# A change to a kernel

A Trainium2 kernel in raw Bass. Each change is traced through the code before it is run; then its result is given, and at the end why.

## The inputs

From the reference program:

~~~python
D_MODEL = 1024
BATCH = 1
SEQ = 1024
DEPTH = 1
MIX_WIDTH = D_MODEL
RWKV_WIDTH = MIX_WIDTH // 2
RWKV_HEAD_DIM = 64
RWKV_HEADS = RWKV_WIDTH // RWKV_HEAD_DIM
RWKV_DECAY_LORA = 64
RWKV_AAA_LORA = 64
RWKV_GATE_LORA = 128
RWKV_GN_EPS = 64e-5
GLA_WIDTH = MIX_WIDTH - RWKV_WIDTH
GLA_HEADS = 4
GLA_DV = GLA_WIDTH // GLA_HEADS
GLA_DK = GLA_DV // 2
GLA_KEY_WIDTH = GLA_HEADS * GLA_DK
GLA_GATE_LORA = 16
GLA_GATE_TEMP = 16.0
GLA_CHUNK = 64
CONV_WIDTH = 3
PLE_DIM = 256
D_FF = -(-8 * D_MODEL // (3 * 256)) * 256
NORM_EPS = 1e-6
RWKV_SPLITS = (RWKV_WIDTH, 2 * RWKV_WIDTH, 3 * RWKV_WIDTH,
               3 * RWKV_WIDTH + 2 * RWKV_DECAY_LORA,
               3 * RWKV_WIDTH + 2 * RWKV_DECAY_LORA + RWKV_AAA_LORA)
RWKV_IN_WIDTH = RWKV_SPLITS[-1] + RWKV_GATE_LORA
GLA_SPLITS = (2 * GLA_KEY_WIDTH + GLA_WIDTH, 2 * GLA_KEY_WIDTH + 2 * GLA_WIDTH)
GLA_IN_WIDTH = GLA_SPLITS[-1] + 2 * GLA_GATE_LORA
IN_WIDTH = RWKV_IN_WIDTH + GLA_IN_WIDTH
GRID_W = 64
def setup_inputs(seed=0):
    out = dict(first_inputs(seed))
    for name, value in second_inputs(seed + 1).items():
        if name != "x":
            out[name + "_2"] = value
    return out
def setup_inputs(seed=0):
    import zlib
    import numpy as np
    out = dict(_drawn_inputs(seed))
    spreads = {}
    factors = {'rwkv_ln_b': 5.857,
     'gla_a_up': 3.0,
     'ple_gate_b': 8.0,
     'ctx_2': 6.264,
     'c_ctx_2': 3.003,
     'b_ada_2': 3.407,
     'norm1_g_2': 8.0,
     'norm2_g_2': 22.074,
     'dw_bias_2': 36.919,
     'conv_ln_g_2': 51.803,
     'conv_ln_b_2': 47.371,
     'rpb_2': 25.1,
     'final_g_2': 21.769}
    for name, (base, spread) in spreads.items():
        noise = np.random.default_rng([zlib.crc32(name.encode()), seed]).standard_normal(out[name].shape)
        drawn = base * np.exp(spread * noise) if base else spread * noise
        out[name] = __import__('jax').numpy.asarray(drawn.astype(out[name].dtype))
    for name, factor in factors.items():
        out[name] = (out[name] * factor).astype(out[name].dtype)
    return out
~~~

## The kernel

This version passes the check below. Parts that the changes do not touch are left out, as marked.

~~~python
import math
from contextlib import ExitStack
import numpy as np
import concourse.bass as bass
from concourse import mybir
F32 = mybir.dt.float32
F32R = mybir.dt.float32r
ALU = mybir.AluOpType
ACTF = mybir.ActivationFunctionType
AX = mybir.AxisListType
PART = 128
TOK = 1024
# ... lines 13 to 21 left out
NSUB = 16
# ... lines 23 to 86 left out
    inv = (np.float32(10000.0) ** (-np.arange(n, dtype=f) / n)).astype(f)
    tok = np.arange(TOK)
    ch = np.arange(64)
    p = np.where((ch < 32)[:, None], (tok // GRID)[None, :], (tok % GRID)[None, :]).astype(f)
    ang = (p * inv[ch % n][:, None]).astype(f)
    sign = np.where((ch % 32) < 16, -1.0, 1.0).astype(f)[:, None]
    c["rope_cos"] = np.tile(np.cos(ang), (2, 1)).astype(f)
    c["rope_sin"] = np.tile(np.sin(ang) * sign, (2, 1)).astype(f)
    c["swap"] = (s == (q ^ 16)).astype(f)
    cs = np.clip(np.arange(GRID) - WIN_C // 2, 0, GRID - WIN_C)
    inside = (np.arange(GRID)[None, :] >= cs[:, None]) & (np.arange(GRID)[None, :] < cs[:, None] + WIN_C)
    c["col_mask"] = np.tile(np.where(inside, 0.0, NEG).astype(f), (2, 1))
    return c
class Count:
    real = False
    def __init__(self, nc, name, step):
        self.sem, self.step, self.n, self.at = nc.alloc_semaphore(name), step, 0, {}
    def one(self, *name):
        self.n += 1
        if name:
            self.at[name] = self.n
        return self.sem, self.step
    def __getitem__(self, name):
        return self, self.at[name if isinstance(name, tuple) else (name,)] if self.real else 0
    def now(self):
        return self, self.n
class Mute:
    def __getattr__(self, name):
        return self
    def __call__(self, *a, **k):
        return self
class Engine(Count):
    def __init__(self, nc, name, eng):
        super().__init__(nc, name, 1)
        self.queue, self.e, self.seen = eng, Mute(), {}
    def wait_ge(self, *marks):
        for counter, n in marks:
            if counter.real and n > self.seen.get(counter, 0):
                self.seen[counter] = n
                self.e.wait_ge(counter.sem, n * counter.step)
    @property
    def c(self):
        self.wait_ge((self, self.n))
        return self.e
def two(x):
    return x.rearrange("p (h t) -> p h t", h=2)
def half(h):
    return slice(h * HALF, (h + 1) * HALF)
def blk(n):
    return slice(n * PART, (n + 1) * PART)
def rep(ap, n):
    return ap.unsqueeze(1).to_broadcast([ap.shape[0], n] + list(ap.shape[1:]))
def rep_mid(ap, n):
    return ap.unsqueeze(2).to_broadcast([ap.shape[0], ap.shape[1], n, ap.shape[2]])
def rep_last(ap, n):
    return ap.to_broadcast([ap.shape[0], ap.shape[1], n])
H01 = [slice(0, 64), slice(64, 128)]
class Columns:
    def __init__(self):
        self.rows, self.at, self.n = [], {}, 0
    def add(self, name, ap2d):
        self.at[name] = self.n
        r = 0
        while r < ap2d.shape[0]:
            k = min(ap2d.shape[0] - r, PART - self.n % PART)
            self.rows.append((self.n, k, ap2d[r:r + k, :]))
            self.n += k
            r += k
class Kernel:
    def __init__(self, nc, ins, out):
        self.nc, self.i, self.out = nc, ins, out
        self.counters = []
        self.pe = self.engine("pe", nc.tensor)
        self.act = self.engine("act", nc.scalar)
        self.dve = self.engine("dve", nc.vector)
        self.pool = self.engine("pool", nc.gpsimd)
        self.sp = self.engine("sp", nc.sync)
        self.engines = (self.pe, self.act, self.dve, self.pool, self.sp)
        self.t_misc, self.t_h, self.t_st, self.t_in = (self.transfer(n) for n in ("t_misc", "t_h", "t_st", "t_in"))
        self.t_n, self.t_z, self.t_keep = (self.transfer(n) for n in ("t_n", "t_z", "t_keep"))
# ... lines 167 to 172 stand in the diff
        self.t_d = [self.transfer(f"t_d{n}") for n in range(2)]
        self.t_out = [self.transfer(f"t_out{n}") for n in range(2)]
        self.ps = nc.alloc_psum_tensor("ps", [PART, 8, HALF], F32)
        self.room, self.made, self.also = 0, 0, {}
        self.dram = {}
        for n, shape in (("h", (NBLK, PART, D)), ("rows", (4, D)), ("la", (NBLK, PART, 512)), ("sg", (2, NBLK + 1, PART, RW)), ("lo", (3, PART, TOK)),
                         ("nd", (2, LANES, PART, CH)), ("zd", (2, 8, 4, 2, 2, 16, 16)), ("v", (PART, 4, TOK)), ("y_gla", (PART, 4, TOK)),
                         ("rpb", (HEADS, RPB_R, GRID, PART))):
            self.dram[n] = nc.dram_tensor(f"{n}_dram", shape, F32, kind="Internal").ap()
    def engine(self, name, queue):
        e = Engine(self.nc, name, queue)
        self.counters.append(e)
        return e
    def transfer(self, name):
        t = Count(self.nc, name, 16)
        self.counters.append(t)
        return t
    def sb(self, name, shape, dt=F32):
        n = 4
        for s in shape[1:]:
            n *= s
        self.made += 1
        t = self.nc.alloc_sbuf_tensor_at(f"{name}_{self.made}", shape, dt, offset=self.base + self.room)
        self.room += -(-n // 32) * 32
        assert self.base + self.room <= self.nc.sbuf_usable_end, (name, self.room)
        return t
    def meet(self, me, name, *more):
        me.at["end", name] = me.n
        if more:
            self.also[name] = more
        me.wait_ge(*(other["end", name] for other in self.engines), *self.also.get(name, ()))
    def col(self, name, k=0, rows=PART):
        at = self.cols_at[name] + k
        return self.cols[0:rows, at:at + 1]
    def bank2(self, j, m=PART, w=HALF):
        return self.ps[0:m, 2 * (j % 2):2 * (j % 2) + 2, 0:w]
    def setup(self, stack):
        self.plan()
    def block1(self):
        self.programs(False)
    def block2(self):
        self.programs(True)
    def programs(self, real):
        Count.real = real
        for c in self.counters:
            c.n = 0
        for e in self.engines:
            e.seen = {}
            e.e = e.queue if real else Mute()
        for program in (self.sp_program, self.pe_program, self.act_program, self.dve_program, self.pool_program):
            program()
    def plan(self):
        i, sb = self.i, self.sb
        c = Columns()
        for n in ("norm_mix_pre", "norm_mix_post", "norm_ffn_pre", "norm_ffn_post", "norm_ple", "ple_gate_b",
                  "rwkv_a0", "rwkv_k_k", "rwkv_k_a", "rwkv_ln_w", "rwkv_ln_b", "norm1_g_2", "norm2_g_2",
                  "b_ada_2", "dw_bias_2", "conv_ln_g_2", "conv_ln_b_2"):
            c.add(n, i[n].rearrange("a (n p) -> (a n) p", p=PART))
        c.add("rwkv_r_k", i["rwkv_r_k"].rearrange("a (n two) p -> (a n) (two p)", two=2))
        mu = i["rwkv_mu"]
        c.add("mu", mu[:, 0:3 * RW + PART].rearrange("a (n p) -> (a n) p", p=PART))
        c.add("mu_g", mu[:, 1728:1856])
        c.add("mu_a", mu[:, 1664:1728])
        c.add("gla_norm", i["gla_norm"])
        c.add("conv", i["gla_conv"].rearrange("a w b (n p) -> (a w b n) p", p=PART))
        c.add("dw", i["dw_kernel_2"].rearrange("a w (n p) -> (a w n) p", p=PART))
        c.add("final_g", i["final_g_2"].rearrange("(n p) -> n p", p=PART))
        c.add("c_2", i["c_2"].rearrange("a (n p) -> (a n) p", p=PART))
        c.add("c_ctx", i["c_ctx_2"].rearrange("(n p) -> n p", p=PART))
        self.columns, self.cols_at, self.nt = c, c.at, -(-c.n // PART)
        self.base = -(-self.nc.sbuf_base // 32) * 32
        self.cols = sb("cols", [PART, self.nt * PART])
        self.ident, self.ones = sb("ident", [PART, PART]), sb("ones", [PART, PART])
        self.st = sb("small", [PART, 3, 64])
        self.mod, self.gain, self.cc = sb("mod", [PART, 48, 2]), sb("gain", [PART, 3, DC]), sb("cc", [PART, DC, 2])
        self.x_y, self.eps = sb("x_y", [PART, NBLK]), sb("eps", [PART, 1])
        r0 = self.room
        self.rows = sb("rows", [PART, self.nt, PART])
        self.room = self.r0 = r0
        self.plan_block1()
        self.plan_tail()
    def plan_block1(self):
# ... lines 255 to 285 left out
        self.g_VT = sb("g_VT", [PART, NSUB, 2, PART])
# ... lines 287 to 328 left out
        self.ZZ, self.ZZ2 = [sb("s_ZZ", [PART, 4, 2, 2, CH]) for k in range(2)], sb("s_ZZ2", [PART, LANES, 2, CH])
# ... lines 330 to 336 left out
        self.VT = sb("s_VT", [PART, NSUB, 4, CH])
# ... lines 338 to 475 left out
        sp, w = self.sp, blocks[j]
# ... lines 477 to 487 left out
    def split_low(self, eng, tag, ring, blocks, j):
        n = blocks[j].shape[0] // PART * blocks[j].shape[1]
        eng.wait_ge(self.act[tag, "wh", j])
        if j >= 2:
            eng.wait_ge(self.pe[tag, j - 2])
        eng.e.tensor_tensor(ring[2][j % 2][:, 0:n], ring[0][j % 2][:, 0:n], ring[1][j % 2][:, 0:n].bitcast(F32), ALU.subtract) \
            .then_inc(*eng.one(tag, "wl", j))
# ... lines 495 to 556 left out
        sp = self.sp
# ... lines 558 to 616 left out
    def gla_in_sp(self):
        sp, i, blocks = self.sp, self.i, self.gla_blocks()
# ... lines 619 to 636 left out
        sp.e.dma_start(self.dram["rpb"].rearrange("h r q c -> (h r) q c"), rep(self.rp[:], GRID)).then_inc(*self.t_h.one("rpb"))
# ... lines 638 to 640 left out
        sp.e.dma_start(self.dram["la"].rearrange("n p c -> p n c"), self.g_la[:]).then_inc(*self.t_misc.one("la"))
# ... lines 642 to 650 left out
        after = {(j, 1): (lambda t=j - 2: decays(t)) for j in range(2, 6)}
        after[0, 1] = lambda: self.over_pe("x", NBLK, self.x_w[0][:].rearrange("p a b -> p (a b)"))
# ... lines 653 to 745 left out
    def gla_scan_sp(self):
        sp, i, la = self.sp, self.i, self.dram["la"]
# ... lines 748 to 760 left out
    def gla_chunk(u):
        return (u, NSUB - 1 - u)
# ... lines 763 to 781 left out
    def gla_scan_pe(self):
# ... lines 783 to 792 left out
        for u in range(-2, NSUB):
            n, g = u + 1, u + 2
            if g < NSUB:
                self.gla_sums_pe(g, 0)
            if 0 <= n < NSUB:
                self.gla_scores_pe(n, 0)
            if g < NSUB:
                self.gla_sums_pe(g, 1)
            if u >= 0:
# ... lines 802 to 812 left out
                for d in range(2) if u + 1 < NSUB else ():
# ... lines 814 to 818 left out
            if 0 <= n < NSUB:
# ... lines 820 to 846 left out
    def gla_scan_act(self):
# ... lines 848 to 866 left out
        for u in range(-2, NSUB):
            n, g = u + 1, u + 2
            if 0 <= u < NSUB - 1:
# ... lines 870 to 874 left out
            if g < NSUB:
                exps(g, 0)
            if 0 <= n < NSUB:
                keys(n, 0)
            if g < NSUB:
# ... lines 880 to 884 left out
            if 0 <= n < NSUB:
# ... lines 886 to 893 left out
    def gla_scan_dve(self):
# ... lines 895 to 911 left out
        for u in range(-2, NSUB):
# ... lines 913 to 915 left out
            if 0 <= n < NSUB:
                scores(n, 0)
            for d in range(2) if g < NSUB else ():
# ... lines 919 to 924 left out
            if 0 <= u < NSUB - 1:
# ... lines 926 to 928 left out
            if u >= NBLK:
                dve.wait_ge(pe["g_oo", u], act["g_o", NSUB - 1 - u])
# ... lines 931 to 977 left out
    def rwkv_in_sp(self):
        sp, blocks = self.sp, self.rwkv_blocks()
# ... lines 980 to 982 left out
        sp.e.dma_start(self.dram["y_gla"], self.g_o[:]).then_inc(*self.t_keep.one("y_gla"))
# ... lines 984 to 986 left out
        sp.e.dma_start(self.dram["lo"][0], self.r_wlo[:]).then_inc(*self.t_st.one())
        sp.e.dma_start(self.dram["lo"][1, 0:CH], self.r_alo[:]).then_inc(*self.t_st.one())
        sp.e.dma_start(self.dram["lo"][2], self.r_sglo[:]).then_inc(*self.t_st.one("lo"))
# ... lines 990 to 994 left out
        after = {(j, 1): (lambda g=g: self.ada_sum_pe(g)) for g, j in zip(range(4, 11), (3, 5, 6, 8, 10, 11, 13))}
        after[0, 1] = lambda: self.over_pe("xr", NBLK, self.r_sh[1][:])
# ... lines 997 to 1041 left out
    def rwkv_prep_sp(self):
        sp, i, sg = self.sp, self.i, self.dram["sg"]
        sp.e.dma_start(self.dram["v"], self.rkv[:, 8:12, :]).then_inc(*self.t_keep.one("v"))
        sp.wait_ge(self.dve["mod_rows"])
        sp.e.dma_start(self.dram["rows"].rearrange("r (c p) -> c r p", p=PART), self.mod_rows[:].rearrange("c (r p) -> c r p", p=PART)) \
            .then_inc(*self.t_b[0].one("rows"))
        for dst, src in ((self.r_wlo2[:], self.dram["lo"][0]), (self.r_alo2[:], self.dram["lo"][1, 0:CH]), (self.r_hsel[:], i["k_head_sel"]),
# ... lines 1049 to 1073 left out
        for c in range(4):
            pe.wait_ge(self.dve["kk_sq", c])
            self.token_sums_pe((self.r_t1, self.r_t2)[c % 2][:], self.r_hsel[:], 16 * c, NBLK, "kk_sums", c)
        for c in range(4):
            if c:
                pe.wait_ge(self.dve["kk", c - 1])
            self.over_pe("kk%d" % c, NBLK, self.r_t2)
            if c:
                pe.wait_ge(self.act["av", c - 1])
            for h in range(2):
                mm = pe.e.matmul(ps[:, h, :], self.r_aup[:, blk(c)], self.r_alo2[:, half(h)], start=True, stop=True)
            mm.then_inc(*pe.one("av", c))
        self.meet(pe, "rwkv_prep")
    def rwkv_prep_act(self):
        act = self.act
        for n in range(NBLK):
            act.wait_ge(self.dve["sg", n])
            act.e.activation(self.r_sg[:, n % 2], self.r_sg[:, n % 2], ACTF.Sigmoid).then_inc(*act.one("sg", n))
        self.rsqrt_act("kk", 64)
        for c in range(4):
            act.wait_ge(self.pe["av", c])
            if c:
                act.wait_ge(self.dve["bb", c - 1])
            act.e.activation(two(self.r_a[:]), self.ps[:, 0:2, :], ACTF.Sigmoid, bias=self.col("rwkv_a0", c)).then_inc(*act.one("av", c))
        self.meet(act, "rwkv_prep")
    def rwkv_prep_dve(self):
        dve, kb = self.dve, self.A
        dve.e.memset(self.r_wup[:], 0.0).then_inc(*dve.one("wup0"))
        dve.wait_ge(self.pe["mod_rows"])
        dve.e.tensor_copy(self.mod_rows[:], self.ps[0:DC, 5, :]).then_inc(*dve.one("mod_rows"))
        dve.wait_ge(self.t_misc["r_small"])
        for n in range(NBLK):
            b = n % 2
            dve.wait_ge(self.pe["sg", n])
            if n >= 2:
                dve.wait_ge(self.t_st["sg", n - 1])
            dve.e.tensor_tensor(self.r_sg[:, b], self.ps[:, 2 * b:2 * b + 2, :], self.r_w0[:], ALU.add).then_inc(*dve.one("sg", n))
        ka = self.cols_at["rwkv_k_a"]
        dve.e.tensor_scalar(self.r_omka[:], self.cols[:, ka:ka + 4], -1.0, 1.0, ALU.mult, ALU.add).then_inc(*dve.one())
        for c in range(4):
            kk, k, t = kb[:, c, :], self.rkv[:, 4 + c, :], (self.r_t1, self.r_t2)[c % 2]
            dve.c.tensor_scalar(kk, k, self.col("rwkv_k_k", c), None, ALU.mult).then_inc(*dve.one())
            if c >= 2:
                dve.wait_ge(self.pe["kk_sums", c - 2])
            dve.c.tensor_tensor(t[:], kk, kk, ALU.mult).then_inc(*dve.one("kk_sq", c))
        self.rsqrt_dve("kk", 64, [self.pe["kk_sums", 3]], ALU.max, 1e-24)
        for c in range(4):
            kk, bb, k = kb[:, c, :], kb[:, 4 + c, :], self.rkv[:, 4 + c, :]
            self.over_dve("kk%d" % c, self.st[:, 1, 16 * c:16 * c + 16].rearrange("p (b h) -> p b h", h=2), self.r_t2)
            dve.wait_ge(self.pe["kk%d" % c, "over"])
            dve.c.tensor_tensor(two(kk), two(kk), self.ps[:, 6:8, :], ALU.mult).then_inc(*dve.one("kk", c))
            dve.wait_ge(self.act["av", c])
            dve.c.tensor_tensor(bb, kk, self.r_a[:], ALU.mult).then_inc(*dve.one())
            dve.c.tensor_scalar(self.r_t1[:], self.r_a[:], self.col("rwkv_k_a", c), self.r_omka[:, c:c + 1], ALU.mult, ALU.add).then_inc(*dve.one("bb", c))
            dve.c.tensor_tensor(k, k, self.r_t1[:], ALU.mult).then_inc(*dve.one())
        self.meet(dve, "rwkv_prep")
    def rwkv_scan_sp(self):
        sp, i, sg, pe, dve = self.sp, self.i, self.dram["sg"], self.pe, self.dve
        for t, n in ((self.tri[:].rearrange("p a b -> p (a b)"), i["k_tri"]), (self.gram_mask[:].rearrange("p a b c -> p (a b c)"), i["k_gram_mask"]),
                     (self.lev_mask[:].rearrange("p a b c -> p (a b c)"), i["k_lev_mask"][:, 4 * 2 * CH:]), (self.eye[:], i["k_stack_eye"]),
                     (self.eye16[:].rearrange("p d b c -> p (d b c)"), i["k_eye16"])):
            sp.e.dma_start(t, n).then_inc(*self.t_misc.one("r_const"))
        self.meet(sp, "rwkv_const", self.t_misc["r_const"])
        nd, zd = self.dram["nd"], self.dram["zd"]
        sp.e.dma_start(self.sig[:], sg[:, 0].rearrange("d p c -> p d c")).then_inc(*self.t_in.one("sig", 0))
        for n in range(NSUB):
            if n % 2 == 0 and n // 2 + 1 < NBLK:
                t = n // 2 + 1
                sp.wait_ge(pe["cum", t - 1, 1])
                sp.e.dma_start(self.sig[:], sg[:, t].rearrange("d p c -> p d c")).then_inc(*self.t_in.one("sig", t))
            sp.wait_ge(dve["nm", n, 1])
            sp.e.dma_start(nd[n % 2].rearrange("l p c -> p l c"), self.NM[n % 3][:, :, 0, :]).then_inc(*self.t_n.one("out", n))
            sp.wait_ge(self.t_n["out", n])
            for k in range(8):
                for d in range(2):
                    sp.e.dma_start(self.N16[4 * k:4 * k + 4, d], nd[n % 2, 4 * d:4 * d + 4, 16 * k:16 * k + 16, 16 * (k % 4):16 * (k % 4) + 16]) \
                        .then_inc(*self.t_n.one("in", n))
            sp.wait_ge(dve["x16", n])
            sp.e.dma_start(zd[n % 2].rearrange("k x d w i c -> (k x) (d w i c)"), self.Z16[:].rearrange("p d w i c -> p (d w i c)")) \
                .then_inc(*self.t_z.one("out", n))
# ... lines 1154 to 1162 stand in the diff
    def fb(self, d, b):
        return self.ps[:, 4 * d + b, :].rearrange("p (l t) -> p l t", t=PART)
    def heads_pe(self, d, b, wide, at, terms, *name):
        pe = self.pe
        for x in range(4):
            for H in H01:
                for n, (lhsT, rhs) in enumerate(terms):
                    r, at_x = rhs(4 * d + x, H), x * wide + at
                    mm = pe.e.matmul(self.ps[H, 4 * d + b, at_x:at_x + r.shape[-1]], lhsT(4 * d + x, H), r, start=(n == 0), stop=(n == len(terms) - 1))
        mm.then_inc(*pe.one(*name))
    def cum_pe(self, t):
        pe = self.pe
        pe.wait_ge(self.t_in["sig", t])
        for d in range(2):
            for x in range(4):
                mm = pe.e.matmul(self.ps[:, 4 * d + 2 + x // 2, (x % 2) * 256:(x % 2) * 256 + 256], self.sig[:, d, blk(x)], self.tri[:, d, :],
                                 start=True, stop=True)
            mm.then_inc(*pe.one("cum", t, d))
    def rwkv_scan_pe(self):
        pe, act, dve, ps = self.pe, self.act, self.dve, self.ps
        self.meet(pe, "rwkv_const", self.t_misc["r_const"])
        for b in range(NSUB):
            for x in range(4):
                for H in H01:
                    tr = pe.e.matmul(ps[H, b // 2, (b % 2) * 256 + x * CH:(b % 2) * 256 + (x + 1) * CH], self.rkv[H, 8 + x, b * CH:(b + 1) * CH],
                                     self.eye[H, :], start=True, stop=True)
        tr.then_inc(*pe.one("VT"))
        pe.wait_ge(act["VT"])
        self.cum_pe(0)
        for u in range(-2, NSUB):
            n, m = u + 2, u + 1
            if u >= 0:
                tok = [w[0] // CH for w in self.gla_where(u // 2, u % 2)]
                S, XT, AR, BKT, MM, NM = self.S[u % 2], self.XT[u % 2], self.AR[u % 3], self.BKT[u % 3], self.MM[u % 3], self.NM[u % 3]
                v = lambda l, H: self.VT[H, tok[l // 4], l % 4, :]
                for d in range(2):
                    pe.wait_ge(dve["scaled", u, d])
                    if u % 2 == 0 and u // 2 + 1 < NBLK:
                        pe.wait_ge(act["Ei", u // 2 + 1, d])
                    elif u:
                        pe.wait_ge(act["U", u - 1, d])
                    self.heads_pe(d, 2, CH, 0, ((lambda l, H: MM[H, l, 0, :], v), (lambda l, H: AR[H, l, 0, :], lambda l, H: S[H, l, :])), "rh", u, d)
            if n < NSUB:
                AR_n = self.AR[n % 3]
                for w, name in ((0, "gb"), (1, "gk")):
                    for d in range(2):
                        pe.wait_ge(dve["pr", n, d])
                        if u >= 0:
                            pe.wait_ge(dve["xt", u, d])
                        elif u == -1:
                            pe.wait_ge(act["BKT", 0, d])
                        self.heads_pe(d, w, PART, 0, ((lambda l, H: self.BK[H, l, w, :], lambda l, H: AR_n[H, l].rearrange("p a b -> p (a b)")),), name, n, d)
            if u >= 0:
                for d in range(2):
                    pe.wait_ge(act["Rn", u, d], dve["xt", u, d])
                    self.heads_pe(d, 2, CH, 256, ((lambda l, H: XT[H, l, :], lambda l, H: self.Rn[H, l, :]),), "uu", u, d)
            if n < NSUB:
                for d in range(2):
                    pe.wait_ge(dve["nm", n, d])
                    for x in range(4):
                        for w in range(2):
                            for H in H01:
                                tr = pe.e.matmul(ps[H, 4 * d, x * PART + w * CH:x * PART + (w + 1) * CH], self.BK[H, 4 * d + x, w, :], self.eye[H, :],
                                                 start=True, stop=True)
                    tr.then_inc(*pe.one("tr", n, d))
            if u >= 0:
                for d in range(2):
                    pe.wait_ge(act["U", u, d])
                    if u:
                        pe.wait_ge(dve["y", u - 1, d])
# ... lines 1233 to 1239 stand in the diff
                    else:
                        pe.wait_ge(dve["xt", u, d])
                    self.heads_pe(d, 0, CH, 0, ((lambda l, H: NM_m[H, l, 0, :], lambda l, H: ZZ[H, l % 4, l // 4, 0, :]),), "p4", m, d)
            if u >= 0:
                for d in range(2):
                    pe.wait_ge(dve["S", u, d])
                    self.heads_pe(d, 3, CH, 0, ((lambda l, H: S[H, l, :], lambda l, H: AR[H, l, 1, :]), (v, lambda l, H: MM[H, l, 1, :]),
                                                (lambda l, H: self.U[H, l, :], lambda l, H: NM[H, l, 1, :])), "yy", u, d)
            if 0 <= m < NSUB:
                for d in range(2):
                    pe.wait_ge(dve["t4", m, d])
                    if n < NSUB:
                        pe.wait_ge(dve["mm", n, d])
                    for x in range(4):
                        for H in H01:
                            pe.e.matmul(ps[H, 4 * d + 1, x * PART:x * PART + CH], ZZ[H, x, d, 1, :], self.T[H, 4 * d + x, :], start=True, stop=True)
                            mm = pe.e.matmul(ps[H, 4 * d + 1, x * PART + CH:(x + 1) * PART], self.T[H, 4 * d + x, :], ZZ[H, x, d, 1, :],
                                             start=True, stop=True)
                    mm.then_inc(*pe.one("l4", m, d))
            if u % 2 and (u + 3) // 2 < NBLK:
                if u >= 0:
                    pe.wait_ge(act["U", u, 1], dve["y", u, 1])
                else:
                    pe.wait_ge(act["Ei", 0, 1])
                self.cum_pe((u + 3) // 2)
            if 0 <= m < NSUB:
                for d in range(2):
                    pe.wait_ge(dve["zz", m, d])
                    self.heads_pe(d, 0, CH, 0, ((lambda l, H: NM_m[H, l, 0, :], lambda l, H: ZZ2[H, l, 0, :]),), "p5", m, d)
                for d in range(2):
# ... lines 1270 to 1275 stand in the diff
        self.meet(act, "rwkv_const")
        act.wait_ge(pe["VT"])
        for b in range(8):
            act.e.activation(self.VT[:, 2 * b:2 * b + 2], ps[:, b, :].rearrange("p (b x c) -> p b x c", b=2, c=CH), ACTF.Copy).then_inc(*act.one("VT"))
        def exps(t):
            for d in range(2):
                cum = ps[:, 4 * d + 2:4 * d + 4, :].rearrange("p b (l x t) -> p (b l) x t", l=2, x=2)
                act.wait_ge(pe["cum", t, d])
                if t:
                    act.wait_ge(dve["pr", 2 * t - 1, d])
                act.e.activation(self.Ex[:, L[d]], cum[:, :, 1, :], ACTF.Exp).then_inc(*act.one())
                act.e.activation(self.En[:, L[d]], cum[:, :, 0, :], ACTF.Exp, scale=-1.0).then_inc(*act.one())
# ... lines 1288 to 1293 stand in the diff
                    act.e.activation(self.Rn[:, L[d]], self.hb(d, 2), ACTF.Copy, scale=-1.0).then_inc(*act.one("Rn", u, d))
                for d in range(2):
                    act.wait_ge(pe["uu", u, d])
                    act.e.activation(self.U[:, L[d]], self.hb(d, 2, 256), ACTF.Copy).then_inc(*act.one("U", u, d))
            if u + 2 < NSUB:
                for d in range(2):
                    act.wait_ge(pe["tr", u + 2, d])
                    act.e.activation(self.BKT[(u + 2) % 3][:, L[d]].rearrange("p l w c -> p l (w c)"), self.fb(d, 0), ACTF.Copy) \
                        .then_inc(*act.one("BKT", u + 2, d))
            if u % 2 and (u + 3) // 2 < NBLK:
                exps((u + 3) // 2)
        self.meet(act, "rwkv_scan")
    def rwkv_scan_pool(self):
        pool = self.pool
        for x in (self.S[0][:], self.B[:, 0:4, :], self.ZZ[0][:], self.ZZ[1][:]):
            pool.e.memset(x, 0.0).then_inc(*pool.one())
        self.meet(pool, "rwkv_const")
        self.meet(pool, "rwkv_scan")
    def substitute_dve(self, n):
        dve = self.dve
        dve.wait_ge(self.t_n["in", n])
        if n:
            dve.wait_ge(self.t_z["out", n - 1])
        dve.c.tensor_copy(self.Z16[:, :, 1], self.eye16[:]).then_inc(*dve.one())
        N, Z = self.N16[:, 0], self.Z16[:, 0, 1]
        def both(x, second, first, rest):
            return bass.AP(tensor=x.tensor, offset=x.offset + first, ap=[x.ap[0], [second - first, 2]] + rest)
        for s in range(15):
            p, q, k = 15 - s, s, 15 - s
            zn, nn = 512, 256
            part = self.tmp16[:, 0:2 * k * (s + 1)].rearrange("p (d i c) -> p d i c", d=2, i=k)
            rows = both(Z, zn + (q + 1) * 16, p, [[16, k], [1, s + 1]])
            pivot = both(Z, zn + q * 16, p * 16 + p, [[0, k], [1, s + 1]])
            col = both(N, nn + (q + 1) * 16 + q, p, [[16, k], [0, s + 1]])
            dve.c.tensor_tensor(part, col, pivot, ALU.mult).then_inc(*dve.one())
            dve.c.tensor_tensor(rows, rows, part, ALU.subtract).then_inc(*dve.one())
        dve.c.tensor_copy(self.Z16[:, :, 0], self.Z16[:, :, 1].rearrange("p d i c -> p d c i")).then_inc(*dve.one("x16", n))
    def rwkv_scan_dve(self):
        pe, act, dve, ps = self.pe, self.act, self.dve, self.ps
        L = [slice(0, 4), slice(4, 8)]
        rkv, kb = self.rkv, self.A
        dve.e.memset(self.last[:], 1.0).then_inc(*dve.one())
        self.meet(dve, "rwkv_const", self.t_misc["r_const"])
        for d in range(2):
            dve.at["scaled", 0, d] = dve.n
        def products(n):
            t, AR, F = n // 2, self.AR[n % 3], self.F[n % 3]
            where = self.gla_where(t, n % 2)
            for d in range(2):
                tok, s = where[d]
                tc, W = slice(s * CH, (s + 1) * CH), slice(tok, tok + CH)
                last = s * CH + (CH - 1 if d == 0 else 0)
                dve.wait_ge(act["Ei", t, d])
                if n >= 3:
                    dve.wait_ge(pe["yy", n - 3, d])
                if n:
                    dve.wait_ge(pe["tr", n - 1, d])
                dve.c.tensor_tensor(F[:, L[d]], self.last[:, L[d]], self.Ei[:, L[d], last:last + 1], ALU.mult).then_inc(*dve.one())
                dve.e.tensor_tensor(AR[:, L[d], 0], kb[:, 0:4, W], self.Ex[:, L[d], tc], ALU.mult).then_inc(*dve.one())
                dve.e.tensor_tensor(self.BK[:, L[d], 0], kb[:, 4:8, W], self.En[:, L[d], tc], ALU.mult).then_inc(*dve.one())
                dve.e.tensor_tensor(AR[:, L[d], 1], rkv[:, 0:4, W], self.Ei[:, L[d], tc], ALU.mult).then_inc(*dve.one())
                dve.e.tensor_tensor(self.BK[:, L[d], 1], rkv[:, 4:8, W], self.En[:, L[d], tc], ALU.mult).then_inc(*dve.one())
                dve.c.tensor_copy(self.last[:, L[d]], self.Ei[:, L[d], last:last + 1]).then_inc(*dve.one("pr", n, d))
        products(0)
        for u in range(-2, NSUB):
            n, m = u + 2, u + 1
            if n < NSUB:
                for w, to, name in ((0, self.NM[n % 3], "nm"), (1, self.MM[n % 3], "mm")):
                    for d in range(2):
                        dve.wait_ge(pe[("gb", "gk")[w], n, d])
                        dve.e.tensor_tensor(to[:, L[d]].rearrange("p l a b -> p l (a b)"), self.fb(d, w),
                                            rep(self.gram_mask[:, d].rearrange("p a b -> p (a b)"), 4), ALU.mult).then_inc(*dve.one(name, n, d))
            if u >= 0:
                S, Sn = self.S[u % 2], self.S[(u + 1) % 2]
                for d in range(2):
                    dve.wait_ge(pe["ss", u, d])
                    dve.e.tensor_tensor(Sn[:, L[d]], S[:, L[d]], self.hb(d, 3), ALU.add).then_inc(*dve.one("S", u, d))
                if m < NSUB:
                    for d in range(2):
                        dve.wait_ge(dve["S", u, d])
                        dve.e.tensor_tensor(Sn[:, L[d]], Sn[:, L[d]], rep_last(self.F[m % 3][:, L[d]], CH), ALU.mult).then_inc(*dve.one("scaled", m, d))
            if 0 <= m < NSUB:
# ... lines 1376 to 1384 left out
            if 0 <= m < NSUB:
                for d in range(2):
                    dve.wait_ge(pe["l4", m, d])
                    dve.e.tensor_tensor(self.ZZ2[:, L[d]], self.ZZ[m % 2][:, :, d],
                                        self.fb(d, 1).rearrange("p l (w c) -> p l w c", w=2), ALU.subtract).then_inc(*dve.one("zz", m, d))
# ... lines 1390 to 1395 left out
            if u + 3 < NSUB:
                products(u + 3)
            if n < NSUB:
                self.substitute_dve(n)
        self.meet(dve, "rwkv_scan")
    def rwkv_out_sp(self):
        sp, i = self.sp, self.i
        for dst, src in ((self.r_hones[:], i["k_head_ones"]), (self.r_hsel2[:], i["k_head_sel"]), (self.r_gup[:], i["rwkv_g_up"][0]),
                         (self.r_sglo2[:], self.dram["lo"][2])):
            sp.e.dma_start(dst, src).then_inc(*self.t_misc.one("ro"))
        sp.e.dma_start(self.rkv[:, 8:12, :], self.dram["v"]).then_inc(*self.t_keep.one("v_back"))
        sp.e.dma_start(self.B[:, 4:8, :], self.dram["y_gla"]).then_inc(*self.t_in.one("y_gla_back"))
# ... lines 1408 to 1416 left out
    def low_in_place(self, eng, low, x, high, *name):
        eng.e.tensor_tensor(low, x, high.bitcast(F32), ALU.subtract).then_inc(*eng.one(*name))
# ... lines 1419 to 1516 left out
    def row_sp(self, dst, src, counter, name):
        self.sp.e.dma_start(dst[:], src.to_broadcast([PART, D])).then_inc(*counter.one(name))
# ... lines 1519 to 1559 left out
        sp, i = self.sp, self.i
# ... lines 1561 to 1628 left out
        sp, pe = self.sp, self.pe
# ... lines 1630 to 1809 left out
    def ple_sp(self):
        sp, i, pe = self.sp, self.i, self.pe
# ... lines 1812 to 1820 left out
        self.row_sp(self.g5, self.dram["rows"][0:1, :], self.t_b[3], "g5")
        for t in range(NBLK):
# ... lines 1823 to 1827 left out
            sp.e.dma_start(self.dram["h"][t], self.H[:, t, :]).then_inc(*self.t_h.one("h3", t))
# ... lines 1829 to 2021 left out
    def mixers2_sp(self):
        sp, i, pe, act, dve = self.sp, self.i, self.pe, self.act, self.dve
# ... lines 2024 to 2035 left out
        for h in range(HEADS):
            src = bass.AP(tensor=self.dram["rpb"].tensor, offset=h * RPB_R * GRID * PART + GRID - 1,
# ... lines 2038 to 2074 left out
        after = {(j, 0): (lambda j=j: self.context_product_pe(j)) for j in range(12, 20)}
        after[0, 0] = lambda: self.hx_turn_pe(NBLK - 2)
        after[1, 0] = lambda: self.hx_turn_pe(NBLK - 1)
        after[1, 1] = self.context_pe
# ... lines 2079 to 2232 left out
        sp = self.sp
# ... lines 2234 to 2387 left out
    def mix2_sp(self):
        sp, i = self.sp, self.i
        self.row_sp(self.g1_row, self.dram["rows"][1:2, :], self.t_b[0], "g1_row")
        self.row_sp(self.g7, self.dram["rows"][2:3, :], self.t_b[1], "g7")
        for t in range(NBLK):
            sp.e.dma_start(self.H2[:, t, :], self.dram["h"][t]).then_inc(*self.t_r[t].one("h3", t))
# ... lines 2394 to 2485 left out
    def mlp2_sp(self):
        w1, w2 = self.i["w_mlp1_2"][0], self.i["w_mlp2_2"][0]
        def rows():
            self.row_sp(self.g2_row, self.dram["rows"][3:4, :], self.t_b[2], "g2_row")
# ... lines 2490 to 2537 left out
        sp, out = self.sp, self.out.rearrange("b (n p) c -> n p (b c)", p=PART)
# ... lines 2539 to 2560 left out
~~~

## The check

Each version is built for the chip and then run in the instruction-level simulator with its race detector on. The run must end, and the outputs must be finite and agree with the reference within bounds. A version can fail by a data race, a semaphore race, a deadlock, NaN or inf, wrong values, a read of memory that it has not written, or a refusal by the build. The simulator fills memory that was never written with NaN and refuses most reads of bytes that still belong to an earlier tile.

## Change 1, to the kernel above

~~~diff
--- before.py
+++ after.py
@@ -167,6 +167,7 @@
         self.t_k, self.t_r = ([self.transfer(f"{n}{k}") for k in range(8)] for n in ("t_k", "t_r"))
         self.t_b = [self.transfer(f"t_b{k}") for k in range(4)]
         self.t_lat = [self.transfer(f"t_lat{k}") for k in range(2)]
+        self.t_zb = self.transfer("t_zb")
         self.t_x = [self.transfer(f"t_x{k}") for k in range(3)]
         self.t_a = [self.transfer(f"t_a{k}") for k in range(4)]
         self.t_w = [self.transfer(f"t_w{n}") for n in range(2)]
@@ -1154,9 +1155,7 @@
             sp.wait_ge(self.t_z["out", n])
             if n >= 2:
                 sp.wait_ge(pe["l4", n - 2, 1], dve["zz", n - 2, 1])
-            for k in range(8):
-                sp.e.dma_start(self.ZZ[n % 2][16 * k:16 * k + 16, :, :, :, 16 * (k % 4):16 * (k % 4) + 16].rearrange("i x d w c -> i (x d w) c"),
-                               zd[n % 2, k].rearrange("x d w i c -> i (x d w) c")).then_inc(*self.t_z.one("in", n))
+            self.inverse_back(sp, self.t_z, n, range(0, 8, 2))
         self.meet(sp, "rwkv_scan")
     def hb(self, d, b, at=0):
         return self.ps[:, 4 * d + b, at:at + 256].rearrange("p (l t) -> p l t", t=CH)
@@ -1233,7 +1232,7 @@
                     self.heads_pe(d, 3, CH, 0, ((lambda l, H: BKT[H, l, 1, :], v), (lambda l, H: BKT[H, l, 0, :], lambda l, H: self.U[H, l, :])), "ss", u, d)
             if 0 <= m < NSUB:
                 NM_m, ZZ, ZZ2 = self.NM[m % 3], self.ZZ[m % 2], self.ZZ2
-                pe.wait_ge(self.t_z["in", m])
+                pe.wait_ge(self.t_z["in", m], self.t_zb["in", m])
                 for d in range(2):
                     if n < NSUB:
                         pe.wait_ge(act["BKT", n, d])
@@ -1270,6 +1269,11 @@
                     pe.wait_ge(dve["t5", m, d])
                     self.heads_pe(d, 1, CH, 0, ((lambda l, H: self.T[H, l, :], lambda l, H: ZZ2[H, l, 1, :]),), "l5", m, d)
         self.meet(pe, "rwkv_scan")
+    def inverse_back(self, eng, counter, n, ks):
+        zd = self.dram["zd"]
+        for k in ks:
+            eng.e.dma_start(self.ZZ[n % 2][16 * k:16 * k + 16, :, :, :, 16 * (k % 4):16 * (k % 4) + 16].rearrange("i x d w c -> i (x d w) c"),
+                            zd[n % 2, k].rearrange("x d w i c -> i (x d w) c")).then_inc(*counter.one("in", n))
     def rwkv_scan_act(self):
         pe, act, dve, ps = self.pe, self.act, self.dve, self.ps
         L = [slice(0, 4), slice(4, 8)]
@@ -1288,6 +1292,11 @@
                 act.e.activation(self.Ei[:, L[d]], cum[:, :, 0, :], ACTF.Exp).then_inc(*act.one("Ei", t, d))
         exps(0)
         for u in range(-2, NSUB):
+            if 0 <= u + 1 < NSUB:
+                act.wait_ge(self.t_z["out", u + 1])
+                if u >= 1:
+                    act.wait_ge(pe["l4", u - 1, 1], dve["zz", u - 1, 1])
+                self.inverse_back(act, self.t_zb, u + 1, range(1, 8, 2))
             if u >= 0:
                 for d in range(2):
                     act.wait_ge(pe["rh", u, d])
~~~

### Trace

1. Hunks in order.
 - `self.t_zb = self.transfer("t_zb")`: one new DMA counter with step 16, registered in `counters`.
 - `rwkv_scan_sp`: the loop of eight loads into `ZZ[n % 2]` becomes `inverse_back(sp, self.t_z, n, range(0, 8, 2))`, four loads on `t_z`.
 - `rwkv_scan_pe`: the wait before "p4" also takes `self.t_zb["in", m]`.
 - New method `inverse_back`: the same two access patterns on a given engine and counter.
 - `rwkv_scan_act`: at the top of each u, for n = u+1 in 0..15, waits on `t_z["out", n]`, and for u >= 1 on "l4" and "zz" of n-2; then loads for k = 1, 3, 5, 7 on `t_zb`.

2. The counter. The printed constructor makes 5 engine counters and 42 transfer counters, so `t_zb` is number 48 by the printed lines, against the 256 semaphores on the core, of which some are reserved. `programs` resets `c.n` for all counters, and the mute pass fills `at`. In that pass PE runs before ACT, but `__getitem__` returns 0 while `real` is false. In the real pass `t_zb["in", m]` holds the last of four, 4(m+1). The arguments of `then_inc` are evaluated even when `act.e` is `Mute`, so the counts agree in both passes. Clear.

3. Coverage and legality. SP takes k = 0, 2, 4, 6 and ACT k = 1, 3, 5, 7: partitions 0-15, 32-47, 64-79, 96-111 against 16-31, 48-63, 80-95, 112-127. Together all eight blocks, no overlap. The column slice `16 * (k % 4)` is unchanged. The source `zd[n % 2, k]` is DRAM and the target SBUF, same dtype, so a plain copy; the Trainium skill (DMA: Bandwidth & Descriptors) allows plain DMAs from ACT as HWDGE, on the same 16 engines as SP. Each load keeps its shape, with partitions in dim 0.

4. Values on `t_z`. Each n now gives 1 "out" and 4 "in": out 0 = 1, in 0 = 5, out 1 = 6, in 1 = 10, out 15 = 76, in 15 = 80. Names are looked up, so no printed wait keeps the old 9 per n. Can later increments fill an earlier wait? The Trainium skill warns that two DMAs in flight on one semaphore can meet a wait too early. For "out" n the threshold is 16(5n+1); SP issues "in" n only after `sp.wait_ge(self.t_z["out", n])`, so nothing later is in flight before that total. ACT's new wait has the same threshold; reaching it late, after "in" n has begun, only finds a higher value.

5. For "in" n, could "out" n+1 increment before all four have landed? "out" n+1 follows `sp.wait_ge(dve["x16", n+1])`. `substitute_dve(n+1)` runs at the end of DVE trip u = n-1, after that trip's `dve.wait_ge(pe["l4", m, d])` with m = n. PE issues "l4" n after its wait on `t_z["in", n]` and `t_zb["in", n]`. So PE has already seen 16·5(n+1) before the next "out" is issued. The same chain covers `t_zb`: ACT issues batch n+1 only after "out" n+1, hence after PE saw batch n complete. Neither counter can be overfilled.

6. Does ACT read `zd` before it is written? `act.wait_ge(self.t_z["out", u + 1])` stands before the loads; u = -1 waits for 16, u = 0 for 96, u = 14 for 1216. The full count means landed data. In reverse, "out" n+2 rewrites `zd[n % 2]`; it follows "x16" n+2, which follows "l4" n+1, later on PE than the wait for `t_zb["in", n]`. ACT's reads of slot n % 2 are finished.

7. Reuse of `ZZ[n % 2]`. Printed readers of batch n-2 are PE "p4" and "l4", and the DVE subtraction "zz". ACT at n = u+1 waits for `pe["l4", u - 1, 1]` and `dve["zz", u - 1, 1]` when u >= 1. At u = 1, n = 2 waits for batch 0; at u = 14, n = 15 waits for batch 13. Trips u = -1 and 0 load batches 0 and 1, first uses. The d = 1 marks count above d = 0, and PE matmuls complete in order per the Trainium skill. DVE lines 1376-1384 and 1390-1395 are left out; ACT's bar equals SP's printed one.

8. First contents. Pool clears both `ZZ` tensors, then enters `meet(pool, "rwkv_const")`. ACT calls `self.meet(act, "rwkv_const")` before any load, and that waits for every engine's "end", Pool's count included. So the memsets precede ACT's loads.

9. Readers must wait on both halves. PE's wait before "p4" names both counters. `l4` comes later on PE; DVE's "zz" m waits for "l4" m, so it inherits both.

10. Can the waits on ACT's queue form a cycle? ACT trip u now blocks on "x16" u+1, from DVE trip u-1.
 - u = -1: "x16" 0 is at the end of DVE trip -2, which needs "gb"/"gk" 0, "tr" 0, `Ei` 0, and N16 loads by SP after "nm" 0. PE's "gb" 0 needs only "pr" 0. ACT trip -2 supplies "BKT" 0. No dependence on ACT trip -1.
 - u = 0: DVE trip -1 runs `products(2)`, which waits on `Ei` 1, from `exps(1)` at the end of ACT trip -1, already earlier on the queue. It also needs "l4" 0, whose "p4" 0 needs batch 0, issued at the top of trip -1.
 - u = 5: DVE trip 4 runs `products(7)`, needing `Ei` 3 (ACT trip 3), "yy" 4 and "tr" 6 (PE trip 4). PE trip 4 needs "Rn", "U" 4 and "BKT" 6 of ACT trip 4 and batch 5, issued at its top. All precede ACT trip 5.
 - SP before "out" 6 waits for "cum" 3 (PE trip 3), and for "l4" and "zz" 3 in its trip 5; both earlier.
 - ACT's other two waits at u = 5 are on "l4" and "zz" 4, from trip 3.
 - u = 14 loads batch 15 in the same manner; u = 15 skips the block.
 So ACT always waits on work of an earlier trip, and nothing there waits on a later ACT trip.

11. End of phase. `meet(act, "rwkv_scan")` counts no DMA, but PE has waited for `t_zb["in", 15]` in trip 14, before its own "end" mark. No load is outstanding beyond the meeting.

12. Weighing. No fault follows from the printed lines. The riskiest new access is ACT's load into `ZZ[n % 2]` on a second queue: `act.wait_ge(pe["l4", u - 1, 1], dve["zz", u - 1, 1])` closes its overwrite and the doubled PE wait closes its read. The remaining doubt is the omitted DVE lines. The forecast is a pass.

Verdict before the run: it passes the check (chance of passing: 90 in 100).

### Result

The version passed the check.

## Why change 1 passed

A near version failed with a semaphore race:

~~~text
SemaphoreRace: PE (I-5142) waits for semaphore $110 t_z >= 80, which can be met by SP (I-569) (incremented it to 16), SP (I-571) (incremented it to 32), Activation (I-21814) (incremented it to 48), SP (I-572) (incremented it to 64), Activation (I-21815) (incremented it to 80) and also by SP (I-569) (incremented it to 16), SP (I-573) (incremented it to 96), Activation (I-21816) (incremented it to 112), SP (I-574) (incremented it to 128), Activation (I-21817) (incremented it to 144): on hardware the wait may pass after either.
~~~

From that version to this one:

~~~diff
--- before.py
+++ after.py
@@ -168,4 +168,5 @@
         self.t_b = [self.transfer(f"t_b{k}") for k in range(4)]
         self.t_lat = [self.transfer(f"t_lat{k}") for k in range(2)]
+        self.t_zb = self.transfer("t_zb")
         self.t_x = [self.transfer(f"t_x{k}") for k in range(3)]
         self.t_a = [self.transfer(f"t_a{k}") for k in range(4)]
@@ -1155,5 +1156,5 @@
             if n >= 2:
                 sp.wait_ge(pe["l4", n - 2, 1], dve["zz", n - 2, 1])
-            self.inverse_back(sp, n, range(0, 8, 2))
+            self.inverse_back(sp, self.t_z, n, range(0, 8, 2))
         self.meet(sp, "rwkv_scan")
     def hb(self, d, b, at=0):
@@ -1232,5 +1233,5 @@
             if 0 <= m < NSUB:
                 NM_m, ZZ, ZZ2 = self.NM[m % 3], self.ZZ[m % 2], self.ZZ2
-                pe.wait_ge(self.t_z["in", m])
+                pe.wait_ge(self.t_z["in", m], self.t_zb["in", m])
                 for d in range(2):
                     if n < NSUB:
@@ -1269,9 +1270,9 @@
                     self.heads_pe(d, 1, CH, 0, ((lambda l, H: self.T[H, l, :], lambda l, H: ZZ2[H, l, 1, :]),), "l5", m, d)
         self.meet(pe, "rwkv_scan")
-    def inverse_back(self, eng, n, ks):
+    def inverse_back(self, eng, counter, n, ks):
         zd = self.dram["zd"]
         for k in ks:
             eng.e.dma_start(self.ZZ[n % 2][16 * k:16 * k + 16, :, :, :, 16 * (k % 4):16 * (k % 4) + 16].rearrange("i x d w c -> i (x d w) c"),
-                            zd[n % 2, k].rearrange("x d w i c -> i (x d w) c")).then_inc(*self.t_z.one("in", n))
+                            zd[n % 2, k].rearrange("x d w i c -> i (x d w) c")).then_inc(*counter.one("in", n))
     def rwkv_scan_act(self):
         pe, act, dve, ps = self.pe, self.act, self.dve, self.ps
@@ -1296,5 +1297,5 @@
                 if u >= 1:
                     act.wait_ge(pe["l4", u - 1, 1], dve["zz", u - 1, 1])
-                self.inverse_back(act, u + 1, range(1, 8, 2))
+                self.inverse_back(act, self.t_zb, u + 1, range(1, 8, 2))
             if u >= 0:
                 for d in range(2):
~~~

The easiest place to break was PE's read of `ZZ` in "p4", now that two queues fill it. The line that keeps it right is `pe.wait_ge(self.t_z["in", m], self.t_zb["in", m])`. Of the loads, each counter holds only one queue's four per batch, so the total it waits for means all four.

The near version called `inverse_back(act, u + 1, range(1, 8, 2))` and put every load on `self.t_z.one("in", n)`. In the real pass SP's program numbers first and PE's program runs before ACT's, so PE's `t_z["in", 0]` was 5: one "out" plus SP's four loads, hence the threshold 80. But nine increments were due, 144 in all. The message shows 80 reached by I-569 (likely "out" 0) plus two SP and two Activation loads, or by I-569 plus the other two of each. PE could pass with four of the eight blocks missing.

The deciding rule comes from the message, and from the Trainium skill (DMA: Bandwidth & Descriptors): transfers in flight on one semaphore can fill each other's wait.

With `t_zb`, `t_z` has 5 increments per n, all from SP's transfers. ACT's loads are ordered after `act.wait_ge(self.t_z["out", u + 1])`, and their overwrite of a slot after the "l4" and "zz" waits. Chip behaviour was not run.

The trace in hindsight. The forecast was right. Steps 4, 5 and 9 decided it: counters that are not shared, five increments per n on `t_z`, and PE waiting on both. The recounted thresholds 16, 96 and 1216 hold. Step 2's total of 48 counters holds too, but its phrase "`t_zb` is number 48" does not: the line stands right after `t_lat`, so `t_zb` is the 35th counter made.

Step 10 is false in one phrase, "ACT always waits on work of an earlier trip". That holds for the waits added at the top of the loop; `act.wait_ge(pe["rh", u, d])` and the "uu" u and "tr" u+2 waits are on PE's same trip u. No cycle follows.

The pass settles, in the simulator, the open doubt over DVE lines left out, which steps 7 and 12 named.

To carry over. When part of a batch of DMA loads moves to a second issuing queue, check that the consumer's semaphore threshold can be reached only by all loads of the batch. A separate counter per queue, with a wait on each, does that here.
